# A change to a kernel

A Trainium2 kernel in Tile for eight cores. Each change is traced through the code before it is run; then its result is given, and at the end why.

## The inputs

From the reference program:

~~~python
D_MODEL = 1024
BATCH = 1
SEQ = 1024
DEPTH = 1
MIX_WIDTH = D_MODEL
ATTN_WIDTH = MIX_WIDTH // 2
CONV_WIDTH = MIX_WIDTH - ATTN_WIDTH
DIFF_HEAD_DIM = 64
V_HEAD_DIM = 2 * DIFF_HEAD_DIM
N_ATTN_HEADS = ATTN_WIDTH // V_HEAD_DIM
CONV_KERNEL = 31
FFN_HIDDEN = ((-(-8 * D_MODEL // 3) + 255) // 256) * 256
PLE_DIM = 256
Q_BLOCK = 128
IN_COLS = 3 * ATTN_WIDTH + 2 * CONV_WIDTH
EPS = 1e-6
kernel_name = "hybrid_diffattn_conformer_conv_block"
_drawn_inputs = setup_float32
def setup_float32(seed: int = 0) -> dict:
    key = jax.random.key(0)
    ks = jax.random.split(key, 24)
    f32 = jnp.float32
    def nrm(k, shape, scale):
        return jax.random.normal(k, shape, f32) * scale
    def gain(k, shape):
        return 1.0 + 0.05 * jax.random.normal(k, shape, f32)
    L = DEPTH
    return {
        "x": nrm(ks[0], (BATCH, SEQ, D_MODEL), 1.0),
        "p": nrm(ks[1], (DEPTH, BATCH, SEQ, PLE_DIM), 1.0),
        "attn_norm": gain(ks[2], (L, D_MODEL)),
        "w_in": nrm(ks[3], (L, D_MODEL, IN_COLS), D_MODEL ** -0.5),
        "q_norm": gain(ks[4], (L, DIFF_HEAD_DIM)),
        "k_norm": gain(ks[5], (L, DIFF_HEAD_DIM)),
        "lambda_q1": nrm(ks[6], (L, DIFF_HEAD_DIM), 0.1),
        "lambda_k1": nrm(ks[7], (L, DIFF_HEAD_DIM), 0.1),
        "lambda_q2": nrm(ks[8], (L, DIFF_HEAD_DIM), 0.1),
        "lambda_k2": nrm(ks[9], (L, DIFF_HEAD_DIM), 0.1),
        "head_norm": gain(ks[10], (L, V_HEAD_DIM)),
        "conv_w": nrm(ks[11], (L, CONV_KERNEL, CONV_WIDTH), CONV_KERNEL ** -0.5),
        "conv_b": nrm(ks[12], (L, CONV_WIDTH), 0.02),
        "conv_ln_g": gain(ks[13], (L, CONV_WIDTH)),
        "conv_ln_b": nrm(ks[14], (L, CONV_WIDTH), 0.02),
        "w_out": nrm(ks[15], (L, MIX_WIDTH, D_MODEL), MIX_WIDTH ** -0.5),
        "ffn_norm": gain(ks[16], (L, D_MODEL)),
        "w_gate": nrm(ks[17], (L, D_MODEL, FFN_HIDDEN), D_MODEL ** -0.5),
        "w_up": nrm(ks[18], (L, D_MODEL, FFN_HIDDEN), D_MODEL ** -0.5),
        "w_down": nrm(ks[19], (L, FFN_HIDDEN, D_MODEL), FFN_HIDDEN ** -0.5),
        "ple_norm": gain(ks[20], (L, D_MODEL)),
        "w_ple_gate": nrm(ks[21], (L, D_MODEL, D_MODEL), D_MODEL ** -0.5),
        "w_ple_proj": nrm(ks[22], (L, PLE_DIM, D_MODEL), PLE_DIM ** -0.5),
    }
def setup_float32(seed=0):
    import zlib
    import numpy as np
    out = dict(_drawn_inputs(seed))
    spreads = {}
    factors = {'lambda_q1': 184.04,
     'lambda_k2': 200.0,
     'conv_b': 4.334,
     'conv_ln_g': 2.72,
     'conv_ln_b': 7.948,
     'ple_norm': 26.15,
     'q_norm': 4.344,
     'k_norm': 3.82,
     'head_norm': 2.886,
     'lambda_k1': 8.0,
     'ffn_norm': 2.883}
    for name, (base, spread) in spreads.items():
        noise = np.random.default_rng([zlib.crc32(name.encode()), seed]).standard_normal(out[name].shape)
        drawn = base * np.exp(spread * noise) if base else spread * noise
        out[name] = __import__('jax').numpy.asarray(drawn.astype(out[name].dtype))
    for name, factor in factors.items():
        out[name] = (out[name] * factor).astype(out[name].dtype)
    return out
def setup_inputs():
    return {k: jnp.asarray(v).astype(jnp.bfloat16) for k, v in setup_float32(0).items()}
~~~

## The kernel

This version passes the check below. Parts that the changes do not touch are left out, as marked.

~~~python
import contextlib
import numpy as np
import ml_dtypes
from concourse import bass, mybir
from concourse.libnrt import (
    TRN2_NUM_CORES_PER_NODE,
    PhysicalAddress,
    get_dma_mask_from_physical,
    logical_to_physical_core_id,
)
NODE = TRN2_NUM_CORES_PER_NODE
BF = mybir.dt.bfloat16
F32 = mybir.dt.float32
F16 = mybir.dt.float16
AX = mybir.AxisListType.X
HALF = 1408
NJ = 11
# ... lines 18 to 20 left out
EPS = 1e-6
# ... lines 22 to 41 left out
def kernel(tc, ins, outs):
# ... lines 43 to 45 left out
    out = outs[0]
    b16_np, e16_np, f32_np, per_np = const_tables()
    b16_d = nc.inline_tensor(b16_np, name="b16_c")
    e16_d = nc.inline_tensor(e16_np, name="e16_c")
    f32_d = nc.inline_tensor(f32_np, name="f32_c")
    per_d = nc.inline_tensor(per_np, name="per_c")
    def arms():
        for arm in tc.SwitchCoreId([POOL], n=n_arms):
            tab = T[arm.node_id_4 & 1]
            yield arm, tab, tab.index(arm.pa.phys)
    def send_to(cc, arm, dst_phys, o, i, sem):
        pa = PhysicalAddress.from_phys(dst_phys)
        cc.remote_dma(o, i, remote_sem=sem, pid=pa.pnc, routing_id=pa.rid,
                      dma_engine_mask=get_dma_mask_from_physical(arm.pa.phys, dst_phys))
    def send_partner(cc, o, i, sem):
        for arm, tab, me in arms():
            send_to(cc, arm, tab[me ^ 1], o, i, sem)
    def after(inst, dep):
        if dep is not None:
            tc.add_manual_dep(inst.ins, dep.ins.name, mybir.DependencyInfo(mybir.DependencyClass.Sync, mybir.DependencyReason.DATA), reason="pace")
    x = ins["x"]
    w_in = ins["w_in"]
    with contextlib.ExitStack() as st:
        cp = st.enter_context(tc.sbuf_pool(name="const", bufs=1))
        wp = st.enter_context(tc.sbuf_pool(name="wts", bufs=1))
        sp = st.enter_context(tc.sbuf_pool(name="work", bufs=1))
        sp2 = st.enter_context(tc.sbuf_pool(name="work2", bufs=2))
        ps = st.enter_context(tc.psum_pool(name="ps", bufs=2))
        psw = st.enter_context(tc.psum_pool(name="psw", bufs=1))
        pid = nc.sync.partition_id()
        pid_a = nc.scalar.partition_id()
        pid_p = nc.gpsimd.partition_id()
        hh_s, half_s = nc.sync.snap(pid // 2), nc.sync.snap(pid % 2)
        hh_a = nc.scalar.snap(pid_a // 2)
        hh_p = nc.gpsimd.snap(pid_p // 2)
        xall = sp.tile([128, 4, 1024], BF, name="xall", tag="e1")
        xt = [xall[:, t, :] for t in range(4)]
        wqkv = sp.tile([128, 8, 3, 128], BF, name="wqkv", tag="wqkv")
        wag = sp.tile([128, 2, 8, 128], BF, name="wag", tag="wag")
        def w_cols(hh, s):
            return w_in[0, :, bass.ds(hh * 128 + s * 512, 128)].rearrange("(kt p) c -> p kt c", p=128)
        lam4 = cp.tile([128, 4, 64], BF, name="lam4")
        for i, nm in enumerate(("lambda_q1", "lambda_k1", "lambda_q2", "lambda_k2")):
            nc.scalar.dma_start(out=lam4[:, i, :], in_=ins[nm][0:1, :].broadcast_to([128, 64]))
        for t in range(4):
            nc.sync.dma_start(out=xt[t], in_=x[0, bass.ds(half_s * 512 + t * 128, 128), :])
        for s in (1, 0, 2):
            nc.sync.dma_start(out=wqkv[:, :, s, :], in_=w_cols(hh_s, s))
        e16 = cp.tile([128, 128], F16, name="e16")
        nc.gpsimd.dma_start(out=e16[:], in_=e16_d[:, :])
        gA = cp.tile([128, 8], BF, name="gA")
        nc.gpsimd.dma_start(out=gA[:], in_=ins["attn_norm"][0, :].rearrange("(t c) -> c t", c=128))
        b16 = cp.tile([128, 256], BF, name="b16")
        nc.gpsimd.dma_start(out=b16[:], in_=b16_d[:, :])
        identb, o512 = b16[:, 0:128], b16[:, 128:129]
        cw = cp.tile([31, 128], BF, name="cw")
        nc.gpsimd.dma_start(out=cw[:], in_=ins["conv_w"][0, :, bass.ds(hh_p * 128, 128)])
        per = cp.tile([128, 8], F32, name="per")
        nc.gpsimd.dma_start(out=per[:], in_=per_d[bass.ds(pid_p, 1), :, :].rearrange("o p c -> (o p) c"))
        nslope, a_sl, b_sl, m0, m1 = (per[:, i:i + 1] for i in range(5))
        vec = cp.tile([128, 16], BF, name="vec")
        for m in range(2):
            nc.sync.dma_start(out=vec[64 * m:64 * m + 64, 0:1], in_=ins["q_norm"][0:1, :].rearrange("o c -> c o"))
            nc.sync.dma_start(out=vec[64 * m:64 * m + 64, 1:2], in_=ins["k_norm"][0:1, :].rearrange("o c -> c o"))
        nc.sync.dma_start(out=wag[:, 1], in_=w_cols(hh_s, 4))
        nc.sync.dma_start(out=wag[:, 0], in_=w_cols(hh_s, 3))
        f32c = cp.tile([128, 256], F32, name="f32c")
        nc.sync.dma_start(out=f32c[:], in_=f32_d[:, :])
        identf, onesf = f32c[:, 0:128], f32c[:, 128:256]
        gH = cp.tile([128, 128], BF, name="gH")
        nc.sync.dma_start(out=gH[:], in_=ins["head_norm"][0:1, :].broadcast_to([128, 128]))
        nc.sync.dma_start(out=vec[:, 3:4], in_=ins["conv_b"][0:1, bass.ds(hh_s * 128, 128)].rearrange("o c -> c o"))
        nc.sync.dma_start(out=vec[:, 4:8], in_=ins["conv_ln_g"][0, :].rearrange("(t c) -> c t", c=128))
        nc.sync.dma_start(out=vec[:, 8:12], in_=ins["conv_ln_b"][0, :].rearrange("(t c) -> c t", c=128))
        xr = sp.tile([128, 1024], BF, name="xr")
        pr = sp.tile([128, 256], BF, name="pr")
        for a in range(2):
            nc.sync.dma_start(out=pr[64 * a:64 * a + 64, :], in_=ins["p"][0, 0, bass.ds(pid * 64 + 512 * a, 64), :])
            nc.sync.dma_start(out=xr[64 * a:64 * a + 64, :], in_=x[0, bass.ds(pid * 64 + 512 * a, 64), :])
        wpp = wp.tile([128, 2, 1024], BF, name="wpp")
# ... lines 126 to 132 stand in the diff
        wpg = wp.tile([128, 8, 1024], BF, name="wpg")
        def bulk(gate):
            todo = []
            wo_v = ins["w_out"][0].rearrange("(kt p) d -> p kt d", p=128)
            wpg_v = ins["w_ple_gate"][0].rearrange("(kt p) d -> p kt d", p=128)
            for i in (2, 3, 0, 1):
                todo.append((wo[:, 2 * i:2 * i + 2, :], wo_v[:, 2 * i:2 * i + 2, :]))
            todo.append((gF[:], ins["ffn_norm"][0:1, :].broadcast_to([128, 1024])))
            for j0 in range(0, NJ, 2):
                j1 = min(NJ, j0 + 2)
                for wt, nm in ((wg, "w_gate"), (wu, "w_up")):
                    todo.append((wt[:, :, 128 * j0:128 * j1],
                                 ins[nm][0, :, bass.ds(half_s * HALF + 128 * j0, 128 * (j1 - j0))].rearrange("(kt p) f -> p kt f", p=128)))
# ... lines 146 to 152 stand in the diff
            for o, i in todo:
                d = nc.sync.dma_start(out=o, in_=i)
                after(d, prev[0])
                prev = [prev[1], d]
        def bc(ap, shape, dim):
            return ap.unsqueeze(dim).to_broadcast(shape)
        st.enter_context(tc.manual_schedule(engines={mybir.EngineType.PE, mybir.EngineType.Activation, mybir.EngineType.DVE, POOL}))
        def pow_half(out_, in_, eps):
            nc.gpsimd.tensor_scalar(in_, in_, eps, None, op0=ALU.add)
            nc.gpsimd.tensor_tensor(out=out_, in0=in_, in1=nhalf[:, 0:in_.shape[-1]], op=ALU.pow)
        nhalf = cp.tile([128, 8], F32, name="nhalf")
# ... lines 164 to 172 stand in the diff
        kT = sp.tile([128, 512], F16, name="kT")
        kTp = sp.tile([128, 512], F16, name="kTp")
        qT = sp.tile([128, 512], F16, name="qT")
        vu = sp.tile([128, 544], BF, name="vu")
        vup = sp.tile([128, 544], BF, name="vup")
        gv = cp.tile([128, 16], F32, name="gv")
        cwt = cp.tile([128, 32], BF, name="cwt")
        diag = sp.tile([128, 31, 128], BF, name="diag", tag="e1")
        strip = cp.tile([128, 2, 896], F32, name="strip")
        tps, pqs, qks, rms, sqs = {}, {}, {}, {}, {}
        def A0(t):
            junk = sp2.tile([128, 1024], BF, name="junk", tag="hN")
            ms = sp2.tile([128, 1], F32, name="ms")
            nc.scalar.activation(junk[:], xt[t], ACT.Square, scale=1.0 / 32, accum_out=ms[:])
            rs2 = sp2.tile([128, 1], F32, name="rs2")
            pow_half(rs2[:], ms[:], EPS)
            return rs2
        def A1(t, rs2):
            hb = sp2.tile([128, 1024], F16, name="hb")
            nc.vector.tensor_scalar(hb[:], xt[t], rs2[:], None, op0=ALU.mult)
# ... lines 193 to 200 stand in the diff
            pq = pqs[t - t % 2][:, t % 2, 0:256]
            for k in range(8):
                nc.tensor.matmul(pq, lhsT=hT[:, k, t * 128:(t + 1) * 128], rhs=wqkv[:, k, 0:2].rearrange("p s c -> p (s c)"), start=(k == 0), stop=(k == 7))
            sqs[t] = sp2.tile([128, 4, 64], F32, name="sq")
            nc.scalar.activation(sqs[t][:].rearrange("p a b -> p (a b)"), pq, ACT.Square, scale=0.125)
        def V(t):
            pv = pqs[t - t % 2][:, t % 2, 256:384]
            for k in range(8):
                nc.tensor.matmul(pv, lhsT=hT[:, k, t * 128:(t + 1) * 128], rhs=wqkv[:, k, 2], start=(k == 0), stop=(k == 7))
        def Vc(t):
            nc.scalar.copy(vu[:, t * 128:(t + 1) * 128], pqs[t - t % 2][:, t % 2, 256:384])
        def R(t):
            sm = sp2.tile([128, 4], F32, name="sm")
            nc.vector.reduce_sum(sm[:], sqs[t][:], axis=AX)
            rms[t] = sp2.tile([128, 4], F32, name="rm")
            pow_half(rms[t][:], sm[:], EPS)
        def M(t):
            pq = pqs[t - t % 2][:, t % 2, 0:256]
            qk = sp2.tile([128, 4, 64], F16, name="qk")
            nc.vector.tensor_tensor(qk[:], pq.rearrange("p (a b) -> p a b", a=4), bc(rms[t][:], [128, 4, 64], 2), op=ALU.mult)
            qks[t] = psw.tile([128, 2, 2, 128], F16, name="qkp", tag="w") if t % 2 == 0 else qks[t - 1]
            for i in range(2):
                nc.tensor.transpose(qks[t][:, t % 2, i, :], qk[:, 2 * i:2 * i + 2, :].rearrange("p a b -> p (a b)"), e16[:])
        def X(t):
            nc.scalar.activation(kT[:, t * 128:(t + 1) * 128], qks[t][:, t % 2, 1, :], ACT.Copy, scale=gv[:, 1:2])
            nc.scalar.activation(qT[:, t * 128:(t + 1) * 128], qks[t][:, t % 2, 0, :], ACT.Copy, scale=gv[:, 0:1])
        def diag_taps(t0, t1):
            n = t1 - t0
            nc.gpsimd.tensor_tensor(out=diag[:, t0:t1, :], in0=bc(identb, [128, n, 128], 1), in1=bc(cwt[:, t0:t1], [128, n, 128], 2), op=ALU.mult)
        def diag_act(t0, t1):
            for t in range(t0, t1):
                nc.scalar.activation(diag[:, t, :], identb, ACT.Copy, scale=cwf[:, t:t + 1])
        lp = sp.tile([128, 2, 64], F32, name="lp")
        ls = sp.tile([128, 2], F32, name="ls")
        le = sp.tile([128, 2], F32, name="le")
        lam = cp.tile([128, 8], F32, name="lam")
        cc2 = cp.tile([128, 2], F32, name="cc2")
        epso = cp.tile([128, 1], F32, name="epso")
        U = sp.tile([128, 542], BF, name="U")
        def proj_T(i):
            pt = psw.tile([128, 512], F32, name="pt", tag="mc"[i])
            for k in range(8):
                nc.tensor.matmul(pt[:], lhsT=wag[:, i, k, :], rhs=hT[:, k, :], start=(k == 0), stop=(k == 7))
            return pt
        nc.vector.tensor_tensor(lp[:, 0, :], lam4[:, 0, :], lam4[:, 1, :], op=ALU.mult)
        nc.vector.tensor_tensor(lp[:, 1, :], lam4[:, 2, :], lam4[:, 3, :], op=ALU.mult)
        nc.vector.reduce_sum(ls[:], lp[:], axis=AX)
        nc.scalar.activation(le[:], ls[:], ACT.Exp)
        nc.vector.tensor_tensor(lam[:, 0:1], le[:, 0:1], le[:, 1:2], op=ALU.subtract)
        nc.vector.tensor_scalar(lam[:, 1:2], lam[:, 0:1], 0.8 - 0.6, None, op0=ALU.add)
        nc.vector.scalar_tensor_tensor(lam[:, 2:3], lam[:, 1:2], -1.0, lam[:, 1:2], op0=ALU.mult, op1=ALU.max)
        nc.vector.tensor_scalar(lam[:, 2:3], lam[:, 2:3], 1.0, None, op0=ALU.max)
        nc.vector.reciprocal(cc2[:, 0:1], lam[:, 2:3])
        nc.vector.scalar_tensor_tensor(cc2[:, 1:2], lam[:, 1:2], -1.0, cc2[:, 0:1], op0=ALU.mult, op1=ALU.mult)
# ... lines 255 to 309 stand in the diff
        nc.vector.tensor_copy(vu[:, 512:528], U[:, 15:31])
        nc.vector.tensor_copy(vu[:, 528:544], U[:, 511:527])
        nc.vector.tensor_copy(gv[:, 3:4], vec[:, 3:4])
# ... lines 313 to 325 stand in the diff
        kTs = (kT, kTp)
        vs = (vu, vup)
# ... lines 328 to 334 stand in the diff
            S_ = ps.tile([128, 2, 512], F32, name="S", tag="s")
            for b in range(2):
                nc.tensor.matmul(S_[:, b, :], lhsT=qT[64 * m:64 * m + 64, qt * 128:(qt + 1) * 128],
# ... lines 338 to 347 stand in the diff
            nc.vector.tensor_tensor(rz[:], rz[:], cc2[:], op=ALU.mult)
            D = sp2.tile([128, 2, 128], BF, name="D")
            for m in range(2):
                nc.vector.tensor_scalar(D[:, m, :], identb, rz[:, m:m + 1], None, op0=ALU.mult)
            Ds[qt] = D
        def Wm(qt):
            D = Ds[qt]
            W_ = psw.tile([128, 8, 128], F32, name="W", tag="w")
            for k in range(8):
                for m in range(2):
                    nc.tensor.matmul(W_[:, k, :], lhsT=P8[:, qt % 2, m, k * 128:(k + 1) * 128], rhs=D[:, m, :], start=(m == 0), stop=(m == 1))
# ... lines 359 to 366 stand in the diff
            for k in range(8):
                nc.tensor.matmul(po[:], lhsT=wT[:, k, :], rhs=vs[k // 4][:, (k % 4) * 128:(k % 4 + 1) * 128], start=(k == 0), stop=(k == 7))
            osq = sp2.tile([128, 128], F32, name="osq")
            oss = sp2.tile([128, 1], F32, name="oss")
            nc.scalar.activation(osq[:], po[:], ACT.Square, scale=128 ** -0.5, accum_out=oss[:])
            orss[qt] = sp2.tile([128, 1], F32, name="ors")
            pow_half(orss[qt][:], oss[:], epso[:])
        def O2(qt):
            on = sp2.tile([128, 128], BF, name="on")
            nc.vector.scalar_tensor_tensor(on[:], pos[qt][:], orss[qt][:], gH[:], op0=ALU.mult, op1=ALU.mult)
            pT_ = psw.tile([128, 128], BF, name="poT", tag="m")
            nc.tensor.transpose(pT_[:], on[:], identb)
            nc.scalar.activation(oT[:, 2 * qt:2 * qt + 2, :].rearrange("p a b -> p (a b)"), pT_[:], ACT.Copy, scale=1.0 - (0.8 - 0.6))
        pcs = {}
        def conv(t0, t1):
            if t0 == 0:
                pcs["pc"] = psw.tile([128, 512], F32, name="pc", tag="c")
            pc = pcs["pc"]
            for tap in range(t0, t1):
                nc.tensor.matmul(pc[:], lhsT=diag[:, tap, :], rhs=U[:, tap:tap + 512], start=(tap == 0), stop=(tap == 30))
            if t1 == 31:
# ... lines 388 to 424 stand in the diff
        dab = sp.tile([128, 2, 128], F32, name="dab")
        z = sp.tile([128, 4, 128], F16, name="z", tag="z")
        tz = sp.tile([128, 4, 128], F32, name="tz", tag="tz")
        cT = sp.tile([128, 4, 128], BF, name="cT")
        lnp = {}
        def LN1():
            nc.scalar.activation(ysq[:], y4, ACT.Square)
            pst = psw.tile([128, 2], F32, name="pst", tag="c")
            for i, src in enumerate((y4, ysq)):
                for t in range(4):
                    nc.tensor.matmul(pst[:, i:i + 1], lhsT=src[:, t, :], rhs=o512, start=(t == 0), stop=(t == 3))
            nc.vector.tensor_copy(mv[:, 0:2], pst[:])
            nc.vector.scalar_tensor_tensor(mv[:, 2:3], mv[:, 0:1], -1.0, mv[:, 0:1], op0=ALU.mult, op1=ALU.mult)
            nc.vector.tensor_tensor(mv[:, 3:4], mv[:, 1:2], mv[:, 2:3], op=ALU.add)
            nc.vector.tensor_scalar(mv[:, 3:4], mv[:, 3:4], 0.0, None, op0=ALU.max)
            pow_half(mv[:, 4:5], mv[:, 3:4], EPS)
        def LN2():
            nc.vector.scalar_tensor_tensor(mv[:, 5:6], mv[:, 0:1], -1.0, mv[:, 4:5], op0=ALU.mult, op1=ALU.mult)
            for i in range(2):
                nc.vector.tensor_scalar(dab[:, i, :], identf, mv[:, 4 + i:5 + i], None, op0=ALU.mult)
            pab = lnp["pab"] = psw.tile([128, 2, 128], F32, name="pab", tag="c")
            nc.tensor.matmul(pab[:].rearrange("p a b -> p (a b)"), lhsT=onesf, rhs=dab[:].rearrange("p a b -> p (a b)"), start=True, stop=True)
        def LN3():
            pab = lnp["pab"]
            nc.vector.tensor_tensor(tz[:], y4, bc(pab[:, 0, :], [128, 4, 128], 1), op=ALU.mult)
            nc.vector.tensor_tensor(z[:], tz[:], bc(pab[:, 1, :], [128, 4, 128], 1), op=ALU.add)
            for t in range(4):
                nc.vector.tensor_scalar(z[:, t, :], z[:, t, :], gv[:, 4 + t:5 + t], gv[:, 8 + t:9 + t], op0=ALU.mult, op1=ALU.add)
            nc.scalar.activation(tz[:], z[:], ACT.Tanh)
        def LN4():
            nc.vector.scalar_tensor_tensor(cT[:], tz[:], 1.0, z[:], op0=ALU.add, op1=ALU.mult)
# ... lines 456 to 462 stand in the diff
            nc.vector.tensor_copy(pT[:], pT_ps[:])
            pp = ps.tile([128, 2, 512], F32, name="pp", tag="s")
            for k in range(2):
# ... lines 466 to 478 stand in the diff
        O2(3)
        LN4()
        po1 = psw.tile([128, 2, 512], F32, name="po1", tag="w")
        def w_out(base):
            for t in range(4):
                lh = cT[:, t, :] if base == 4 else o4[:, t, :]
                for n in range(2):
                    nc.tensor.matmul(po1[:, n, :], lhsT=lh, rhs=wo[:, base + t, n * 512:(n + 1) * 512],
                                     start=(base == 4 and t == 0), stop=(base == 0 and t == 3))
# ... lines 488 to 520 stand in the diff
        actT = sp.tile([128, NJ, 2, 128], BF, name="actT", tag="sb8")
        groups = [(0, 1), (2, 3), (4, 5), (6, 7), (8, 9), (10,)]
        gus = {}
        def gate_up(g, rows):
            if g not in gus:
                gus[g] = ps.tile([128, 2, 2, 256], F32, name="gu_ps", tag="s")
            gu = gus[g]
            r0, r1 = rows
            for i, j in enumerate(groups[g]):
                for b, wt in ((0, wg), (1, wu)):
                    for k in range(8):
                        nc.tensor.matmul(gu[:, i, b, 128 * r0:128 * r1], lhsT=wt[:, k, j * 128:(j + 1) * 128], rhs=h2[:, r0:r1, k, :],
                                         start=(k == 0), stop=(k == 7))
        def act(g):
            n = len(groups[g])
            j0 = groups[g][0]
            sl = sp2.tile([128, 2, 256], F32, name="silu", tag="wT")
            nc.scalar.activation(sl[:, 0:n, :], gus[g][:, 0:n, 0, :], ACT.Silu)
            nc.vector.tensor_tensor(actT[:, j0:j0 + n].rearrange("p j a b -> p j (a b)"), gus[g][:, 0:n, 1, :], sl[:, 0:n, :], op=ALU.mult)
        def down(pd, g, r):
            for j in groups[g]:
                for n in range(2):
                    nc.tensor.matmul(pd[n], lhsT=actT[:, j, r, :], rhs=wd[:, j, n * 512:(n + 1) * 512], start=(j == 0), stop=(j == NJ - 1))
        ev = [sp.tile([128, 8, 512], BF, name=f"ev{n}", tag=f"e{n}") for n in range(2)]
        for n in range(2):
            nc.gpsimd.memset(ev[n][:], 0.0)
        gate_up(0, (0, 1))
        gate_up(1, (0, 1))
        gate_up(0, (1, 2))
        act(0)
        gate_up(1, (1, 2))
# ... lines 552 to 564 stand in the diff
        nc.scalar.copy(fdp[:, 0:512], pdp[0])
        nc.vector.tensor_copy(fdp[:, 512:1024], pdp[1])
# ... lines 567 to 598 stand in the diff
~~~

## The check

Each version is built for the chip and then run in the instruction-level simulator with its race detector on. The run must end, and the outputs must be finite and agree with the reference within bounds. A version can fail by a data race, a semaphore race, a deadlock, NaN or inf, wrong values, a read of memory that it has not written, or a refusal by the build. The simulator fills memory that was never written with NaN and refuses most reads of bytes that still belong to an earlier tile. Tile gives a tile its slot at its first write; tiles of one tag take their slots in the order in which the code first writes them, while other ready work may be reordered; a deadlock over slots is found when the kernel is built.

## Change 1, to the kernel above

~~~diff
--- before.py
+++ after.py
@@ -126,7 +126,8 @@
         nc.sync.dma_start(out=wpp[:], in_=ins["w_ple_proj"][0].rearrange("(kt p) d -> p kt d", p=128))
         wo = wp.tile([128, 8, 1024], BF, name="wo")
         gF = cp.tile([128, 1024], BF, name="gF")
-        gP = cp.tile([128, 1024], BF, name="gP")
+        gP = cp.tile([128, 8], BF, name="gP")
+        nc.sync.dma_start(out=gP[:], in_=ins["ple_norm"][0, :].rearrange("(t c) -> c t", c=128))
         wg = wp.tile([128, 8, HALF], BF, name="wg")
         wu = wp.tile([128, 8, HALF], BF, name="wu")
         wd = wp.tile([128, NJ, 1024], BF, name="wd")
@@ -146,7 +147,6 @@
             for j0 in range(0, NJ, 2):
                 j1 = min(NJ, j0 + 2)
                 todo.append((wd[:, j0:j1, :], ins["w_down"][0, bass.ds(half_s * HALF + 128 * j0, 128 * (j1 - j0)), :].rearrange("(j p) d -> p j d", p=128)))
-            todo.append((gP[:], ins["ple_norm"][0:1, :].broadcast_to([128, 1024])))
             for i in range(4):
                 todo.append((wpg[:, 2 * i:2 * i + 2, :], wpg_v[:, 2 * i:2 * i + 2, :]))
             prev = [gate, gate]
@@ -164,9 +164,14 @@
         nc.vector.memset(nhalf[:], -0.5)
         zt = sp.tile([128, 512], BF, name="zt")
         nc.vector.memset(zt[:], 0.0)
-        wps = psw.tile([128, 512], F32, name="wps", tag="w")
-        for i in range(13):
-            nc.tensor.matmul(wps[:], lhsT=zt[:, 0:128], rhs=zt[:], start=True, stop=True)
+        wps = ps.tile([128, 512], F32, name="wps", tag="s")
+        def warm(n):
+            for i in range(n):
+                nc.tensor.matmul(wps[:], lhsT=zt[:, 0:128], rhs=zt[:], start=True, stop=True)
+        def keep(dst, n):
+            for i in range(n):
+                nc.tensor.matmul(dst, lhsT=zt[:, 0:128], rhs=zt[:, 0:dst.shape[-1]], start=False, stop=False)
+        warm(14)
         iot = sp.tile([128, 896], F32, name="iot", tag="x1")
         nc.gpsimd.iota(iot[:], pattern=[[-1, 896]], base=384, channel_multiplier=1, allow_small_or_imprecise_dtypes=True)
         hT = sp.tile([128, 8, 512], F16, name="hT", tag="e0")
@@ -193,8 +198,10 @@
             tps[t] = psw.tile([128, 8, 128], F16, name="tp", tag="mc"[t % 2])
             for k in range(8):
                 nc.tensor.transpose(tps[t][:, k, :], hb[:, k * 128:(k + 1) * 128], e16[:])
-        def Bv(t):
-            nc.vector.tensor_tensor(hT[:, :, t * 128:(t + 1) * 128], tps[t][:], bc(gA[:], [128, 8, 128], 2), op=ALU.mult)
+        def Bv(t, na=0):
+            for k in range(na):
+                nc.scalar.activation(hT[:, k, t * 128:(t + 1) * 128], tps[t][:, k, :], ACT.Copy, scale=gAf[:, k:k + 1])
+            nc.vector.tensor_tensor(hT[:, na:8, t * 128:(t + 1) * 128], tps[t][:, na:8, :], bc(gA[:, na:8], [128, 8 - na, 128], 2), op=ALU.mult)
         def Q(t):
             if t % 2 == 0:
                 pqs[t] = ps.tile([128, 2, 512], F32, name="pq2", tag="s")
@@ -255,55 +262,58 @@
         nc.vector.scalar_tensor_tensor(epso[:], cc2[:, 0:1], EPS, cc2[:, 0:1], op0=ALU.mult, op1=ALU.mult)
         rs0 = A0(0)
         rs1 = A0(1)
+        gAf = cp.tile([128, 8], F32, name="gAf")
+        nc.vector.tensor_copy(gAf[:], gA[:])
         A1(0, rs0)
         rs2_ = A0(2)
+        warm(2)
         A1(1, rs1)
         Bv(0)
         rs3 = A0(3)
+        warm(3)
+        A1(2, rs2_)
+        Bv(1)
+        A1(3, rs3)
+        warm(3)
+        nc.scalar.activation(strip[:, 1, :], iot[:], ACT.Identity, scale=a_sl, bias=b_sl)
+        Q(0)
+        Bv(2, 3)
+        Q(1)
+        Bv(3, 3)
+        R(0)
         cwp = psw.tile([128, 32], BF, name="cwp", tag="w")
         nc.tensor.transpose(cwp[:, 0:31], cw[:], identb[0:31, 0:31])
+        Q(2)
         cwf = cp.tile([128, 32], F32, name="cwf")
         nc.vector.tensor_scalar(cwf[:, 0:31], cwp[:, 0:31], 0.5, None, op0=ALU.mult)
         nc.vector.tensor_copy(cwt[:, 0:31], cwf[:, 0:31])
-        A1(2, rs2_)
-        Q(0)
-        Bv(1)
-        A1(3, rs3)
-        nc.scalar.activation(strip[:, 1, :], iot[:], ACT.Identity, scale=a_sl, bias=b_sl)
-        R(0)
-        Q(1)
-        Bv(2)
-        diag_taps(0, 3)
+        R(1)
         M(0)
-        R(1)
-        Q(2)
         diag_act(22, 25)
-        Bv(3)
+        Q(3)
         nc.vector.tensor_scalar(gv[:, 0:1], vec[:, 0:1], 0.125, None, op0=ALU.mult)
         nc.vector.tensor_copy(gv[:, 1:2], vec[:, 1:2])
-        diag_taps(3, 6)
+        R(2)
         M(1)
-        R(2)
-        Q(3)
         X(0)
-        diag_taps(6, 9)
+        V(0)
+        R(3)
+        M(2)
         X(1)
-        V(0)
         V(1)
-        diag_act(25, 28)
-        M(2)
-        R(3)
         V(2)
+        M(3)
+        X(2)
         V(3)
-        X(2)
+        X(3)
+        diag_taps(0, 6)
         pg = proj_T(1)
-        M(3)
-        X(3)
         tg = sp.tile([128, 512], F32, name="tg", tag="tg")
         nc.scalar.activation(tg[:], pg[:], ACT.Tanh, scale=0.5)
         pa_ = proj_T(0)
         for t in range(4):
             Vc(t)
+        diag_act(25, 31)
         nc.scalar.activation(strip[:, 0, :], iot[:], ACT.Abs)
         nc.scalar.activation(strip[:, 0, :], strip[:, 0, :], ACT.Copy, scale=nslope)
         nc.vector.scalar_tensor_tensor(U[:, 15:527], tg[:], 1.0, pa_[:], op0=ALU.add, op1=ALU.mult)
@@ -313,13 +323,12 @@
         nc.vector.tensor_scalar(gv[:, 4:12], vec[:, 4:12], 0.5, None, op0=ALU.mult)
         with tc.collective(replica_groups=G8, shared_outs=[kTp[:], vup[:]], sems=2, stream="pair") as cc:
             send_partner(cc, kTp[:], kT[:], cc.sems[0])
-            diag_taps(9, 12)
+            diag_taps(6, 12)
             cc.wait_inc(cc.sems[0], 16, acquire=[kTp[:]])
             send_partner(cc, vup[:], vu[:], cc.sems[1])
             diag_taps(12, 17)
             cc.wait_inc(cc.sems[1], 16, acquire=[vup[:]])
         diag_taps(17, 22)
-        diag_act(28, 31)
         oT = sp.tile([128, 8, 64], BF, name="oT")
         sb8 = sp.tile([128, 2, 2, 512], F32, name="sb8", tag="sb8")
         P8 = sp.tile([128, 2, 2, 1024], BF, name="P8", tag="P8")
@@ -328,7 +337,7 @@
         yT = sp.tile([128, 8, 64], BF, name="yT")
         yR = sp.tile([128, 8, 64], BF, name="yR")
         oR = sp.tile([128, 8, 64], BF, name="oR")
-        zzs, Ds, wTs, pos, orss = {}, {}, {}, {}, {}
+        zzs, Ds, wTs, pos, orss, mns = {}, {}, {}, {}, {}, {}
         def S(qt, m):
             if m == 0:
                 zzs[qt] = sp2.tile([128, 2], F32, name="zz")
@@ -338,10 +347,12 @@
                                  rhs=kTs[b][64 * m:64 * m + 64, :], start=True, stop=True)
             off = 384 - 128 * qt
             sb_ = sb8[:, m]
-            mn = sp2.tile([128, 1], F32, name="mn")
+            mn = sp.tile([128, 1], F32, name=f"mn{qt}{m}")
             nc.vector.tensor_tensor_reduce(out=sb_, in0=S_[:], in1=strip[:, :, off:off + 512], scale=-1.0, scalar=3.0e38,
                                            op0=ALU.add, op1=ALU.min, accum_out=mn[:])
-            nc.scalar.activation(P8[:, qt % 2, m, :], sb_.rearrange("p a b -> p (a b)"), ACT.Exp, bias=mn[:], scale=-1.0, accum_out=zzs[qt][:, m:m + 1])
+            mns[qt, m] = mn
+        def X_(qt, m):
+            nc.scalar.activation(P8[:, qt % 2, m, :], sb8[:, m].rearrange("p a b -> p (a b)"), ACT.Exp, bias=mns[qt, m][:], scale=-1.0, accum_out=zzs[qt][:, m:m + 1])
         def W(qt):
             rz = sp2.tile([128, 2], F32, name="rz")
             nc.vector.reciprocal(rz[:], zzs[qt][:])
@@ -359,8 +370,8 @@
             wTs[qt] = (sp2.tile([128, 8, 128], BF, name="wT", tag="wT"), W_)
         def E(qt):
             wT, W_ = wTs[qt]
-            nc.scalar.copy(wT[:, 0:5, :], W_[:, 0:5, :])
-            nc.vector.tensor_copy(wT[:, 5:8, :], W_[:, 5:8, :])
+            nc.scalar.copy(wT[:, 0:4, :], W_[:, 0:4, :])
+            nc.vector.tensor_copy(wT[:, 4:8, :], W_[:, 4:8, :])
         def O1(qt):
             wT, _ = wTs[qt]
             po = pos[qt] = psw.tile([128, 128], F32, name="po", tag="m")
@@ -388,37 +399,45 @@
                 nc.scalar.activation(yT[:].rearrange("p a b -> p (a b)"), pc[:], ACT.Identity, bias=gv[:, 3:4])
         S(0, 0)
         S(0, 1)
+        X_(0, 0)
+        X_(0, 1)
+        S(1, 0)
         nc.vector.tensor_scalar(U[:, 0:15], vup[:, 529:544], m1, None, op0=ALU.mult)
         halo = nc.vector.tensor_scalar(U[:, 527:542], vup[:, 512:527], m0, None, op0=ALU.mult)
         bulk(halo)
-        conv(0, 5)
-        S(1, 0)
-        conv(5, 9)
+        conv(0, 4)
         W(0)
         S(1, 1)
+        X_(1, 0)
         Wm(0)
-        conv(9, 14)
+        conv(4, 9)
         E(0)
+        X_(1, 1)
         S(2, 0)
-        conv(14, 19)
+        conv(9, 13)
         O1(0)
         W(1)
         S(2, 1)
+        X_(2, 0)
         Wm(1)
-        conv(19, 25)
+        conv(13, 18)
         E(1)
         O2(0)
+        X_(2, 1)
         S(3, 0)
-        conv(25, 31)
+        conv(18, 23)
         O1(1)
         W(2)
         S(3, 1)
+        X_(3, 0)
         Wm(2)
+        conv(23, 31)
+        E(2)
+        O2(1)
+        X_(3, 1)
         with tc.collective(replica_groups=G8, shared_outs=[yR[:]], sems=1) as cc:
             inc = cc.remote_dma_broadcast_einops(yR[:], yT[:], remote_sem=cc.sems[0], rearrange="R p S f -> S p R f")
             cc.wait_inc(cc.sems[0], inc, acquire=[yR[:]])
-        E(2)
-        O2(1)
         y4 = yR[:].rearrange("p (t a) f -> p t (a f)", a=2)
         ysq = sp.tile([128, 4, 128], BF, name="ysq")
         mv = sp.tile([128, 8], F32, name="mv")
@@ -456,7 +475,7 @@
         o4 = oR[:].rearrange("p (t a) f -> p t (a f)", a=2)
         pph = sp.tile([128, 1024], F32, name="pph", tag="wqkv")
         def ple_proj():
-            pT_ps = psw.tile([128, 2, 128], BF, name="pT_ps", tag="m")
+            pT_ps = psw.tile([128, 2, 128], BF, name="pT_ps", tag="c")
             for k in range(2):
                 nc.tensor.transpose(pT_ps[:, k, :], pr[:, k * 128:(k + 1) * 128], identb)
             pT = sp.tile([128, 2, 128], BF, name="pT")
@@ -466,13 +485,13 @@
                 for n in range(2):
                     nc.tensor.matmul(pp[:, n, :], lhsT=pT[:, k, :], rhs=wpp[:, k, n * 512:(n + 1) * 512], start=(k == 0), stop=(k == 1))
             nc.scalar.mul(pph[:], pp[:].rearrange("p a b -> p (a b)"), 0.5)
-        ple_proj()
         O1(2)
         W(3)
         Wm(3)
-        LN1()
+        ple_proj()
         E(3)
         O2(2)
+        LN1()
         LN2()
         O1(3)
         LN3()
@@ -488,33 +507,37 @@
         with tc.collective(replica_groups=G8, shared_outs=[oR[:]], sems=1) as cc:
             inc = cc.remote_dma_broadcast_einops(oR[:], oT[:], remote_sem=cc.sems[0], rearrange="R p S f -> S p R f")
             w_out(4)
+            keep(po1[:, 0, :], 5)
             cc.wait_inc(cc.sems[0], inc, acquire=[oR[:]])
         w_out(0)
-        def resid_norm(pacc, res, dst, gB, nm, hNT):
-            ssq = sp.tile([128, 2], F32, name=f"ssq{nm}")
-            sj = sp2.tile([128, 1024], BF, name=f"sj{nm}", tag="hN")
-            hN = sp2.tile([128, 1024], F16, name=f"hN{nm}", tag="hb")
-            for n in range(2):
-                sl = slice(n * 512, (n + 1) * 512)
-                nc.vector.tensor_tensor(dst[:, sl], pacc[n], res[:, sl], op=ALU.add)
-                nc.scalar.activation(sj[:, sl], dst[:, sl], ACT.Square, scale=1.0 / 32, accum_out=ssq[:, n:n + 1])
-            mse = sp.tile([128, 1], F32, name=f"mse{nm}")
-            nc.vector.tensor_tensor(mse[:], ssq[:, 0:1], ssq[:, 1:2], op=ALU.add)
-            rsd = sp.tile([128, 1], F32, name=f"rsd{nm}")
-            pow_half(rsd[:], mse[:], EPS)
-            for n in range(2):
-                sl = slice(n * 512, (n + 1) * 512)
-                nc.vector.scalar_tensor_tensor(hN[:, sl], dst[:, sl], rsd[:], gB[:, sl], op0=ALU.mult, op1=ALU.mult)
-                tp = psw.tile([128, 4, 128], F16, name="tpn", tag="mc"[n])
-                for k in range(4):
-                    nc.tensor.transpose(tp[:, k, :], hN[:, (4 * n + k) * 128:(4 * n + k + 1) * 128], e16[:])
-                if n == 0:
-                    nc.scalar.copy(hNT[:, 0:4, :], tp[:])
-                else:
-                    nc.vector.tensor_copy(hNT[:, 4:8, :], tp[:])
         x1 = sp.tile([128, 1024], F32, name="x1", tag="x1")
         h2 = sp.tile([128, 2, 8, 128], F16, name="h2", tag="wag")
-        resid_norm([po1[:, 0, :], po1[:, 1, :]], xr, x1, gF, "f", h2[:, 0])
+        ssq = sp.tile([128, 2], F32, name="ssq")
+        sj = sp2.tile([128, 1024], BF, name="sj", tag="hN")
+        x1g = sp2.tile([128, 1024], BF, name="x1g", tag="hb")
+        mse = sp.tile([128, 1], F32, name="mse")
+        rsd = sp.tile([128, 1], F32, name="rsd")
+        dg = sp.tile([128, 128], F16, name="dg")
+        hs = [slice(0, 512), slice(512, 1024)]
+        for n in range(2):
+            nc.vector.tensor_tensor(x1[:, hs[n]], po1[:, n, :], xr[:, hs[n]], op=ALU.add)
+            nc.scalar.activation(sj[:, hs[n]], x1[:, hs[n]], ACT.Square, scale=1.0 / 32, accum_out=ssq[:, n:n + 1])
+        nc.vector.tensor_tensor(x1g[:, hs[0]], x1[:, hs[0]], gF[:, hs[0]], op=ALU.mult)
+        nc.vector.tensor_tensor(mse[:], ssq[:, 0:1], ssq[:, 1:2], op=ALU.add)
+        pow_half(rsd[:], mse[:], EPS)
+        nc.vector.tensor_tensor(x1g[:, hs[1]], x1[:, hs[1]], gF[:, hs[1]], op=ALU.mult)
+        nc.vector.tensor_scalar(dg[:], identf, rsd[:], None, op0=ALU.mult)
+        wsc = psw.tile([128, 512], F32, name="wsc", tag="w")
+        for i in range(10):
+            nc.tensor.matmul(wsc[:], lhsT=zt[:, 0:128], rhs=zt[:], start=True, stop=True)
+        for n in range(2):
+            tp = psw.tile([128, 4, 128], F32, name="tpn", tag="mc"[n])
+            for k in range(4):
+                nc.tensor.matmul(tp[:, k, :], lhsT=x1g[:, (4 * n + k) * 128:(4 * n + k + 1) * 128], rhs=dg[:], start=True, stop=True)
+            if n == 0:
+                nc.scalar.copy(h2[:, 0, 0:4, :], tp[:])
+            else:
+                nc.vector.tensor_copy(h2[:, 0, 4:8, :], tp[:])
         with tc.collective(replica_groups=G8, shared_outs=[h2[:, 1]], sems=1, stream="h2") as cc:
             send_partner(cc, h2[:, 1], h2[:, 0], cc.sems[0])
             cc.wait_inc(cc.sems[0], 16, acquire=[h2[:, 1]])
@@ -552,13 +575,20 @@
         act(1)
         pdp_t = psw.tile([128, 2, 512], F32, name="pdp", tag="w")
         pdp = [pdp_t[:, 0, :], pdp_t[:, 1, :]]
+        gPf = cp.tile([128, 8], F32, name="gPf")
+        nc.vector.tensor_copy(gPf[:], gP[:])
         for g in range(2, 6):
             gate_up(g, (0, 2))
             act(g)
             down(pdp, g - 2, 1)
+            for k in (2 * g - 4, 2 * g - 3):
+                nc.vector.tensor_scalar(wpg[:, k, :], wpg[:, k, :], gPf[:, k:k + 1], None, op0=ALU.mult)
         down(pdp, 4, 1)
         pdo = [psw.tile([128, 512], F32, name="pdo", tag="mc"[n]) for n in range(2)]
-        down(pdo, 0, 0)
+        def down_own(n, j0, j1):
+            for j in range(j0, j1):
+                nc.tensor.matmul(pdo[n][:], lhsT=actT[:, j, 0, :], rhs=wd[:, j, n * 512:(n + 1) * 512], start=(j == 0), stop=(j == NJ - 1))
+        down_own(0, 0, 3)
         down(pdp, 5, 1)
         fdp = sp.tile([128, 1024], BF, name="fdp", tag="z")
         rdp = sp.tile([128, 1024], BF, name="rdp", tag="tz")
@@ -567,32 +597,45 @@
         with tc.collective(replica_groups=G8, shared_outs=[rdp[:]], sems=1, stream="fd") as cc:
             send_partner(cc, rdp[:], fdp[:], cc.sems[0])
             cc.wait_inc(cc.sems[0], 16, acquire=[rdp[:]])
-        for g in range(1, 6):
-            down(pdo, g, 0)
-        nc.vector.tensor_tensor(x1[:], x1[:], rdp[:], op=ALU.add)
+        down_own(0, 3, NJ)
+        down_own(1, 0, NJ)
         x2 = sp.tile([128, 1024], F32, name="x2", tag="P8")
-        h3T = sp.tile([128, 8, 128], F16, name="h3T", tag="tg")
-        resid_norm(pdo, x1, x2, gP, "p", h3T[:])
+        x2b = sp2.tile([128, 1024], BF, name="x2b", tag="hb")
+        h3T = sp.tile([128, 8, 128], BF, name="h3T", tag="tg")
+        ssp = sp.tile([128, 2], F32, name="ssp")
+        msp = sp.tile([128, 1], F32, name="msp")
+        rsp = sp.tile([128, 2], F32, name="rsp")
+        sjp = sp2.tile([128, 1024], BF, name="sjp", tag="hN")
         fo = [sp.tile([128, 512], BF, name=f"fo{n}") for n in range(2)]
-        pgts = []
         for n in range(2):
-            pgt = psw.tile([128, 512], F32, name="pgt", tag="mc"[n])
-            pgts.append(pgt)
-            for k in range(8):
-                nc.tensor.matmul(pgt[:], lhsT=h3T[:, k, :], rhs=wpg[:, k, n * 512:(n + 1) * 512], start=(k == 0), stop=(k == 7))
+            nc.vector.tensor_tensor(x1[:, hs[n]], x1[:, hs[n]], rdp[:, hs[n]], op=ALU.add)
+        pgt = ps.tile([128, 2, 512], F32, name="pgt", tag="s")
         for n in range(2):
-            sl = slice(n * 512, (n + 1) * 512)
+            nc.vector.tensor_tensor(x2b[:, hs[n]], pdo[n][:], x1[:, hs[n]], op=ALU.add)
+            tp = psw.tile([128, 4, 128], BF, name="tpb", tag="w")
+            for k in range(4):
+                nc.tensor.transpose(tp[:, k, :], x2b[:, (4 * n + k) * 128:(4 * n + k + 1) * 128], identb)
+            nc.scalar.copy(h3T[:, 4 * n:4 * n + 4, :], tp[:])
+            nc.vector.tensor_tensor(x2[:, hs[n]], pdo[n][:], x1[:, hs[n]], op=ALU.add)
+            nc.scalar.activation(sjp[:, hs[n]], x2[:, hs[n]], ACT.Square, scale=1.0 / 32, accum_out=ssp[:, n:n + 1])
+        nc.vector.tensor_tensor(msp[:], ssp[:, 0:1], ssp[:, 1:2], op=ALU.add)
+        pow_half(rsp[:, 0:1], msp[:], EPS)
+        nc.gpsimd.tensor_scalar(rsp[:, 1:2], rsp[:, 0:1], 0.5, None, op0=ALU.mult)
+        for n, k0 in ((0, 0), (1, 0), (0, 4), (1, 4)):
+            for k in range(k0, k0 + 4):
+                nc.tensor.matmul(pgt[:, n, :], lhsT=h3T[:, k, :], rhs=wpg[:, k, n * 512:(n + 1) * 512], start=(k == 0), stop=(k == 7))
+        for n in range(2):
             th = sp2.tile([128, 512], F32, name="th", tag="wT")
-            nc.scalar.activation(th[:], pgts[n][:], ACT.Tanh, scale=0.5)
-            nc.vector.scalar_tensor_tensor(th[:], th[:], 1.0, pph[:, sl], op0=ALU.add, op1=ALU.mult)
-            nc.vector.tensor_tensor(fo[n][:], th[:], x2[:, sl], op=ALU.add)
+            nc.scalar.activation(th[:], pgt[:, n, :], ACT.Tanh, scale=rsp[:, 1:2])
+            nc.vector.scalar_tensor_tensor(th[:], th[:], 1.0, pph[:, hs[n]], op0=ALU.add, op1=ALU.mult)
+            nc.vector.tensor_tensor(fo[n][:], th[:], x2[:, hs[n]], op=ALU.add)
             with tc.collective(replica_groups=G8, shared_outs=[ev[n][:]], sems=1, stream=f"fin{n}") as cc:
                 for arm, tab, me in arms():
                     send_to(cc, arm, tab[me - me % 8], ev[n][:, me % 8, :], fo[n][:], cc.sems[0])
                     if me % 8 == 0:
                         tot = sum(bin(get_dma_mask_from_physical(tab[me + r], tab[me])).count("1") for r in range(8))
                         cc.wait_inc(cc.sems[0], tot, acquire=[ev[n][:]])
+        for n in range(2):
             for a in range(2):
-                eng = nc.sync if a == 0 else nc.scalar
-                eng.dma_start(out=out[0, 512 * a:512 * a + 512, 512 * n:512 * n + 512].rearrange("(r i) c -> i r c", i=64),
-                              in_=ev[n][64 * a:64 * a + 64, :, :])
+                nc.sync.dma_start(out=out[0, 512 * a:512 * a + 512, 512 * n:512 * n + 512].rearrange("(r i) c -> i r c", i=64),
+                                  in_=ev[n][64 * a:64 * a + 64, :, :])
~~~

### Trace

1. The diff, in order.
- `gP` shrinks to [128,8], with an early sync DMA; its bulk load goes.
- `wps` moves from tag "w" to `ps` tag "s"; `warm` and `keep` are new.
- `Bv` may give `na` blocks of `hT` to ACT, scaled by the new `gAf`.
- The Q/R/M/X/V sequence and the diagonal taps are reordered.
- `S` is split into `S` and `X_`, with one `mn` tile per (qt, m). The `E` split moves to 4/4; conv pieces and the y collective's position move.
- `ple_proj` uses tag "c" and moves; `keep` runs on `po1`.
- `resid_norm` is replaced by a diagonal matmul with `dg`, plus a `wsc` warm tile.
- `wpg` is scaled in place by `gPf`; `down_own` replaces some `down` calls; the tail uses `x2b`, `rsp`, one `pgt` in tag "s", and output DMAs on sync only.

2. PSUM space. Tag "s" holds 4 KiB tiles in two slots, which is 4 banks. `W` is [128,8,128] F32, 2 banks; "m" and "c" take one each. The sum is 8. `pgt` [128,2,512] F32 fits an "s" slot, `wsc` fits "w", and `tpn` at 4·128·4 = 2048 bytes fits one bank. In SBUF, `gP` gives back 2016 bytes; the additions are 256 bytes for `dg` and a few small columns.

3. Tag "s" at the start. `wps` takes one slot, `pq2` of Q(0) the other, and `pq2` of Q(2) needs `wps` released. The last `warm(3)` stands before `Q(0)`, so PE has no later write to `wps`. That closes it.

4. `Bv(2, 3)`: ACT writes `hT` k=0..2 and DVE k=3..7; `bc(gA[:, 3:8], [128, 5, 128], 2)` matches. `gAf` is copied from `gA` before either call. Both engines read one bank of `tps[t]`. The Trainium skill warns that reads by ACT and DVE of one bank collide too, but Tile orders same-bank pairs of different engines within a tensor. `na=0` leaves the old form.

5. Two-slot tiles. `sq`: R(0) precedes Q(2), R(1) precedes Q(3). `rm`: M(0) precedes R(2), M(1) precedes R(3). `hb`: the third needs the transposes of A1(0), earlier on PE. `tp`: Bv(0) precedes A1(2), Bv(1) precedes A1(3).

6. Tag "w", one slot: `cwp`, then `qkp` for t=0,1, then `qkp` for t=2,3. `cwp` is read by DVE into `cwf` before M(0). The code now reads `X(0)`, `V(0)`, `R(3)`, `M(2)`, `X(1)`. M(2) first writes the second `qkp`, yet X(1) still reads the first. Is this a slot deadlock? The transposes of M(2) on PE wait for X(1) on ACT. X(1) needs the transposes of M(1), earlier on PE, and `gv[:, 1:2]`, written earlier by DVE. ACT has X(0) just before X(1), and X(0) needs only M(0). No edge leads from M(2) to X(1); V(1) behind M(2) on PE feeds only Vc. A release depends on all accessors, and X(1) is ready work on another engine, so the order M(1), X(1), M(2) exists. Manual order per engine is kept. The wait closes without a cycle, unless the manual schedule imposed one order across engines, which the printed lines do not show.

7. Taps: ACT 22–24 and 25–30; Pool 0–5, 6–11, 12–16, 17–21. All 31 are covered once. The first write of `diag` follows the last `xall` read in A1(3).

8. `S`/`X_`. `sb8[:, m]` is a single buffer. First trips: S(0,0), S(0,1), X_(0,0), X_(0,1), S(1,0). Middle: X_(1,0) and X_(1,1) precede S(2,0) and S(2,1). Last: X_(2,0) precedes S(3,0), X_(2,1) precedes S(3,1), and X_(3,1) precedes W(3). Each W(qt) follows both X_. `P8[:, 0]` is rewritten by X_(2,0) after Wm(0), and `P8[:, 1]` by X_(3,0) after Wm(1). `zz` of qt=2 is first written after W(0). Separate `mn` tiles have writer S and reader X_.

9. Does DVE/ACT/PE order cycle there? S(3,1) on DVE needs X_(2,1). ACT before X_(2,1) has E(1) and the copy of O2(0), which need Wm(1) and `on(0)`; DVE issues D(1) and `on(0)` before S(3,0). W(2) needs X_(2,1), whose input S(2,1) is earlier on DVE. There is no cycle.

10. Conv pieces 0–4, 4–9, 9–13, 13–18, 18–23, 23–31 are contiguous, with start at 0 and stop at 30. `yT` is written before the collective. E(qt) precedes Wm(qt+1) throughout, and the new `E` split puts each engine on its own bank of `W_`.

11. `ple_proj` in "c": `pc` is read by the `yT` activation first; `pT_ps` is copied before `pst` of LN1. In "m", O2(1) ends before O1(2), and O2(2) before O1(3).

12. `keep(po1[:, 0, :], 5)` adds zeros with `start=False` inside an open group. `w_out(4)` has already written all 512 columns, so the bits are set; a product of zeros changes nothing. `zt` has its own tag and is memset. The group ends in `w_out(0)`.

13. First norm. `tp[c, r] = sum_p x1g[p, c]·dg[p, r] = x1g[r, c]·rsd[r]`: a transpose with the row scale. BF stationary against F16 moving is legal in type width, and both enter the array as 2-byte floats; Q(t) likewise mixes F16 `hT` with BF `wqkv`. Four `start=True` products go to disjoint columns of one bank, and clearing the bits does not clear the data. `wsc` waits for the DVE reads of `po1`; `pdp` waits for the `wsc` matmuls.

14. `wpg` scaling: g=2..5 gives k = 0,1 / 2,3 / 4,5 / 6,7, each once. `gP[c, t] = ple_norm[128t + c]` matches the `(kt p)` rows of `wpg`. Each in-place multiply waits on its bulk DMA, and the gate matmuls follow.

15. `down_own`: n=0 runs j 0–2 then 3–10, n=1 runs 0–10; start j=0, stop j=10. Groups 0 and 1 supply `actT` 0–3 in time. `pdo` has separate banks from `pdp`.

16. Tail. `tpb` takes "w" after both `fdp` copies; the second waits for the ACT copy of the first, which is ahead of any dependent work on ACT. `pgt[:, 0]` and `pgt[:, 1]` are separate banks, so interleaved groups do not clear each other's bits. Tanh takes `0.5·rs` per token row, and tokens are the partitions of `pgt`; `gP` is already in `wpg`. The value equals the old gate apart from bf16 rounding of `x2b` and `wpg`. With a gain near 26, logits have spread near 26, and two roundings of about 0.0017 relative give an error near 0.06, which matters only where the tanh is unsaturated. That resembles bf16 noise, though the bound is not printed.

17. Output DMAs read `ev[n]` after its memset and after the acquire on the receiving core; moving one from ACT to SP changes no data.

18. No certain fault was found. The riskiest access is the second `qkp` written before X(1) in code order, closed by X(1) depending only on M(1) and `gv`. Rounding in the gate is second. The forecast is a pass.

Verdict before the run: it passes the check (chance of passing: 77 in 100).

### Result

The version passed the check.

## Why change 1 passed

A near version deadlocked:

~~~text
concourse.bass_interp.DeadlockException: Deadlock detected!
Tile pT_ps_1292 (needed by I-1293, InstMatmult from kernel.py::480) is waiting for a slot of tag 'm' of pool 'psw' (bufs=1); all of that tag's slots are held by po_1253.
If the tiles on a line above must be live at the same time, raise bufs= for their tag or give some of them another tag.
Core 0, ins I-1294, InstMatmult from kernel.py::480 deadlocked waiting for instruction I-1293, InstMatmult from kernel.py::480 to start in instruction I-1294
Core 0, ins I-1296, InstTensorCopy from kernel.py::482 deadlocked waiting for instruction I-1293, InstMatmult from kernel.py::480 to complete in instruction I-1296
[cut]
~~~

From that version to this one:

~~~diff
--- before.py
+++ after.py
@@ -476,5 +476,5 @@
         pph = sp.tile([128, 1024], F32, name="pph", tag="wqkv")
         def ple_proj():
-            pT_ps = psw.tile([128, 2, 128], BF, name="pT_ps", tag="m")
+            pT_ps = psw.tile([128, 2, 128], BF, name="pT_ps", tag="c")
             for k in range(2):
                 nc.tensor.transpose(pT_ps[:, k, :], pr[:, k * 128:(k + 1) * 128], identb)
~~~

The easiest break was `ple_proj` in its new place. The changed sequence is `O1(2)`, `W(3)`, `Wm(3)`, `ple_proj()`, `E(3)`, `O2(2)`, `LN1()`. `O1(2)` first writes `po`, which holds the only slot of tag "m" (`bufs=1`) until `O2(2)` reads it through `pos[qt][:]`. `O2(2)` stands after `ple_proj()`.

With `pT_ps` in "m", its first transpose on PE needs that slot. Its `nc.vector.tensor_copy(pT[:], pT_ps[:])` is earlier on DVE than the `on` computation in `O2(2)` that would release `po`, and DVE runs in the written order under `manual_schedule`. The copy waits for the transpose, the transpose for the slot, the slot for a DVE instruction behind the copy. The message states it: `pT_ps_1292` waits for "m", held by `po_1253`, and the InstTensorCopy waits for the transpose.

With `tag="c"` the previous holder is `pc`, last read by the `yT` activation in `conv(23, 31)`, issued earlier; the next, `pst`, comes in `LN1()` after the copy of `pT_ps`. The kernel before the change could use "m" because `ple_proj()` stood before `O1(2)` and after `O2(1)`. The rule, one slot per `bufs=1` tag held until its tile's last access (here its last reader), comes from the message and the code.

On a chip. No chip run of this version is shown, and a pass in the simulator leaves that open.

The trace in hindsight. The forecast was right. Step 11 decided it for "c": "`pc` is read by the `yT` activation first; `pT_ps` is copied before `pst` of LN1". It did not note that "m" would have locked against `po` of `O1(2)`.

Step 13's "`wsc` waits for the DVE reads of `po1`; `pdp` waits for the `wsc` matmuls" is true: the three tiles take the one slot of tag "w" in that order. Step 9's "ACT before X_(2,1) has E(1) and the copy of O2(0)" omits `X_(2,0)`, which needs `S(2,0)` and the reads of `P8[:, 0]` by `Wm(0)`, both issued earlier; no cycle follows.

Step 6 left cross-engine order to the builder; the pass settles that the second `qkp` does not lock. Its "X(0) needs only M(0)" is too narrow: `X(0)` also reads `gv`, and the transposes of `M(1)` write the same bank; both come earlier in the code, so the conclusion holds. Step 16's error estimate, about 0.06, had no printed bound to be held against; the check accepts the values. Step 7's 31 taps recount correctly (22, 3 and 6).

To carry over. When a helper that takes a slot of a `bufs=1` tag moves between another tile's first write and its last read, check whether that reader is queued behind the helper's own instructions on an engine kept in written order.
